# A change to a kernel

A Trainium2 kernel in Tile for eight cores. Each change is traced through the code before it is run; then its result is given, and at the end why.

## The inputs

From the reference program:

~~~python
D_MODEL = 1024
BATCH = 1
SEQ = 128
DEPTH = 1
DEC_BATCH = 1
DEC_SEQ = 256
PAST_LEN = 128
GRID_W = 64
D_CONV = D_MODEL
D_RNN = D_MODEL
N_RNN_HEADS = 8
RNN_HEAD_DIM = D_RNN // N_RNN_HEADS
CONV_MIX_W = 3
CONV_MIX_LEFT = 1
RNN_CONV_W = 4
RNN_CONV_LEFT = 2
RG_C = 8.0
N_GROUPS = 4
EXPERTS_PER_GROUP = 8
N_EXPERTS = N_GROUPS * EXPERTS_PER_GROUP
TOP_K = 2
D_EXPERT = 512
EPS = 1e-6
D_IN = 3 * D_CONV + 2 * D_RNN + 2 * D_MODEL
IN_SPLITS = (D_CONV, 2 * D_CONV, 3 * D_CONV, 3 * D_CONV + D_RNN, 3 * D_CONV + 2 * D_RNN,
             3 * D_CONV + 2 * D_RNN + D_MODEL)
F32 = jnp.float32
kernel_name = 'hybrid_conv_rglru_hmoe_diffusion_step'
~~~

The reference program's inputs, by name, type and shape, before any split over the cores:

~~~text
x_prompt: bfloat16 [1, 128, 1024]
x_sample: bfloat16 [1, 256, 1024]
state_rnn: bfloat16 [1, 1, 2, 1024]
c: bfloat16 [1, 1024]
c_ctx: bfloat16 [1024]
w_ada: bfloat16 [1, 1024, 6144]
b_ada: bfloat16 [1, 6144]
g_norm1: bfloat16 [1, 1024]
g_norm2: bfloat16 [1, 1024]
w_in: bfloat16 [1, 1024, 7168]
conv_w: bfloat16 [1, 3, 1024]
w_conv_out: bfloat16 [1, 1024, 1024]
rnn_conv_w: bfloat16 [1, 4, 1024]
rnn_conv_b: bfloat16 [1, 1024]
w_gate_a: bfloat16 [1, 2, 8, 128, 128]
b_gate_a: bfloat16 [1, 2, 1024]
w_gate_x: bfloat16 [1, 2, 8, 128, 128]
b_gate_x: bfloat16 [1, 2, 1024]
lam: bfloat16 [1, 2, 1024]
w_rnn_out: bfloat16 [1, 1024, 1024]
w_o: bfloat16 [1, 1024, 1024]
w_router_group: bfloat16 [1, 1024, 4]
b_router_group: bfloat16 [1, 4]
w_router_expert: bfloat16 [1, 1024, 32]
b_router_expert: bfloat16 [1, 32]
w1: bfloat16 [1, 32, 1024, 512]
w3: bfloat16 [1, 32, 1024, 512]
w2: bfloat16 [1, 32, 512, 1024]
g_final: bfloat16 [1024]
~~~

## The kernel

This version passes the check below. Parts that the changes do not touch are left out, as marked.

~~~python
import contextlib
import concourse.bass as bass
from concourse import mybir
F32 = mybir.dt.float32
BF = mybir.dt.bfloat16
F16 = mybir.dt.float16
I32 = mybir.dt.int32
ALU = mybir.AluOpType
ACT = mybir.ActivationFunctionType
AX = mybir.AxisListType
G = [list(range(8))]
EIGHT = ("core_a", "core_b", "hbm")
T = 384
CAP = 64
EPS = 1e-6
def input_shard_spec():
    last2 = (None, None, EIGHT)
    return {
        "c": (None, EIGHT),
        "c_ctx": (EIGHT,),
        "w_ada": (None, EIGHT, None),
        "conv_w": last2,
        "rnn_conv_w": last2,
        "rnn_conv_b": (None, EIGHT),
        "w_gate_a": (None, None, EIGHT, None, None),
        "w_gate_x": (None, None, EIGHT, None, None),
        "b_gate_a": last2,
        "b_gate_x": last2,
        "lam": last2,
        "state_rnn": (None, None, None, EIGHT),
        "w_conv_out": last2,
        "w_rnn_out": last2,
        "w_o": (None, EIGHT, None),
    }
def kernel(tc, ins, outs):
    nc = tc.nc
    V, P, PE, SP = nc.vector, nc.gpsimd, nc.tensor, nc.sync
    class InOrder:
        def __init__(self, eng):
            self.eng = eng
        def __getattr__(self, name):
            fn = getattr(self.eng, name)
            return lambda *a, **k: tc.keep_in_program_order(fn(*a, **k))
    S = InOrder(nc.scalar)
    with contextlib.ExitStack() as st:
        sb = st.enter_context(tc.sbuf_pool(name="sb", bufs=1))
        ps = st.enter_context(tc.psum_pool(name="ps", bufs=8))
        def tile(shape, dt, name):
            if name in OFF_E:
                return pe.tile(list(shape), dt, name=name, offset=OFF_E[name])
            if name in OFF_R:
                return pr.tile(list(shape), dt, name=name, offset=OFF_R[name])
            return sb.tile(list(shape), dt, name=name)
        pe = st.enter_context(tc.sbuf_pool(name="pe", bufs=1))
        pr = st.enter_context(tc.sbuf_pool(name="pr", bufs=1))
        OFF_E = {"x": 14336, "wadaB": 26624, "ZA": 34816, "H2": 34816,
# ... lines 57 to 61 left out
        OFF_R = {"thr": 0, "thi": 3072, "a": 6144, "a2": 9216, "u": 12288, "xp": 15360, "xc": 16160, "hf": 17696,
# ... lines 63 to 67 left out
        def dep(later, earlier, cls=mybir.DependencyClass.NoSync):
            tc.add_manual_dep(later.ins, earlier.ins.name,
                              mybir.DependencyInfo(cls, mybir.DependencyReason.DATA), reason="order")
        DEPTH = 4
        S.preload_act_table_set("natural_log_exp_and_others")
        prev = []
        def load(out, in_, small=False):
            d = SP.dma_start(out=out, in_=in_)
            if prev:
                dep(d, prev[-1])
            prev[:] = [d]
            if small:
                return d
            if len(last) >= DEPTH:
                dep(d, last[-DEPTH], mybir.DependencyClass.Sync)
            last.append(d)
            return d
        def bank(name):
            return ps.tile([128, 512], F32, name=name, tag="bank")
        pid = SP.partition_id()
        wz = sb.tile([128, 512], F16, name="wz")
        V.memset(wz[:], 0.0)
        def warm(n, mov=None, stat=None):
            p = bank("pw")
            m = wz[:, 0:128] if mov is None else mov
            s_ = wz[:, 0:128] if stat is None else stat
            for _ in range(n):
                PE.matmul(p[0:s_.shape[-1], 0:m.shape[-1]], s_, m, start=True, stop=True)
        warm(36)
        cT = tile([128, 2], BF, "cT")
        P.dma_start(out=cT[:, 0:1], in_=ins["c_ctx"][:].unsqueeze(1))
        P.dma_start(out=cT[:, 1:2], in_=ins["c"][0, :].unsqueeze(1))
        wada = tile([128, 2048], BF, "wada")
        load(wada[:, 0:1024], ins["w_ada"][0, :, 0:1024])
        load(wada[:, 1024:2048], ins["w_ada"][0, :, 1024:2048])
        x = tile([128, 3, 1024], BF, "x")
        load(x[:, 0, :], ins["x_prompt"][0])
        load(x[:, 1, :], ins["x_sample"][0, 0:128])
        load(x[:, 2, :], ins["x_sample"][0, 128:256])
        rows = tile([16, 128], BF, "rows")
        S.dma_start(out=rows[12:14, :], in_=ins["lam"][0])
        S.dma_start(out=rows[3:7, :], in_=ins["rnn_conv_w"][0])
        S.dma_start(out=rows[7:8, :], in_=ins["rnn_conv_b"][:, :])
        ident = tile([128, 128], F16, "ident")
        P.memset(ident[:], 1.0)
        P.affine_select(out=ident[:], in_=ident[:], compare_op=ALU.is_equal, fill=0.0, base=0,
                        pattern=[[-1, 128]], channel_multiplier=1)
        identb = tile([128, 128], BF, "identb")
# ... lines 116 to 119 left out
        P.memset(one1[:], 1.0)
        rowsA = tile([56, 128], BF, "rowsA")
        P.dma_start(out=rows[8:10, :], in_=ins["b_gate_a"][0])
        P.dma_start(out=rows[10:12, :], in_=ins["b_gate_x"][0])
        P.dma_start(out=rowsA[0:48, :], in_=ins["b_ada"][0, :].rearrange("(r j) -> r j", j=128))
        P.dma_start(out=rowsA[48:56, :], in_=ins["g_norm1"][0, :].rearrange("(r j) -> r j", j=128))
        P.dma_start(out=rows[0:3, :], in_=ins["conv_w"][0])
        P.dma_start(out=rows[14:16, :], in_=ins["state_rnn"][0, 0])
        def loadk(nm, key):
            a = tile([128, 8, 128], BF, nm)
            src = ins[key][0].rearrange("(k p) j -> p k j", p=128)
            for hh in range(2):
                load(a[:, 4 * hh:4 * hh + 4], src[:, 4 * hh:4 * hh + 4])
            return a
        win = {}
        wv = ins["w_in"][0]
# ... lines 136 to 142 left out
                wadaB = tile([128, 4096], BF, "wadaB")
# ... lines 144 to 164 left out
        w1, w3, w2 = [], [], []
        def load_expert(e, parts="132"):
            for nm, lst, kk in (("w1", w1, 8), ("w3", w3, 8), ("w2", w2, 4)):
                if nm[1] not in parts:
                    continue
                a = tile([128, kk, 4096 // kk], BF, f"{nm}_{e}")
                src = ins[nm][0, bass.ds(pid + 8 * e, 1)].rearrange("o (k p) j -> p (o k) j", p=128)
                for hh in range(4):
                    load(a[:, hh * kk // 4:(hh + 1) * kk // 4], src[:, hh * kk // 4:(hh + 1) * kk // 4])
                lst.append(a)
        load_expert(0)
        load_expert(1)
        ec = tile([128, 2], F32, "ec")
        S.activation(ec[:], cT[:], ACT.Exp, scale=-1.0)
        V.tensor_scalar_add(ec[:], ec[:], 1.0)
        V.reciprocal(ec[:], ec[:])
        sil = tile([128, 2], F32, "sil")
        V.tensor_mul(sil[:], ec[:], cT[:])
        s4 = tile([128, 4], F16, "s4")
        V.tensor_copy(s4[:, 0:2], sil[:])
        V.tensor_sub(s4[:, 2:4], sil[:], s4[:, 0:2])
        pa = bank("pa")
        for j in range(16):
            PE.matmul(pa[:, 4 * j:4 * j + 4], wada[:, 128 * j:128 * j + 128], s4[:], start=True, stop=True)
        m1s = tile([128, 32], F32, "m1s")
        V.tensor_reduce(m1s[:], pa[:, 0:64].rearrange("p (j h c) -> p j c h", h=2, c=2), AX.X, ALU.add)
        m1r = tile([128, 8, 32], F32, "m1r")
        with tc.collective(replica_groups=G, shared_outs=[m1r[:]], sems=1) as cc:
            n = cc.remote_dma_broadcast_einops(m1r[:], m1s[:], remote_sem=cc.sems[0], repeat="R p f -> S p R f")
            cc.wait_inc(cc.sems[0], n, acquire=[m1r[:]])
        rowsC = tile([16, 128], BF, "rowsC")
        P.dma_start(out=rowsC[0:8, :], in_=ins["g_norm2"][0, :].rearrange("(r j) -> r j", j=128))
        P.dma_start(out=rowsC[8:16, :], in_=ins["g_final"].rearrange("(r j) -> r j", j=128))
# ... lines 198 to 200 left out
        for t in range(3):
            junk = tile([128, 1024], F32, f"junk{t}")
            if t == 1:
                V.scalar_tensor_tensor(junk[:], x[:, t, :], 1.0, x[:, t, :], ALU.mult, ALU.mult, accum_out=ss[:, t:t + 1])
            else:
                S.activation(junk[:], x[:, t, :], ACT.Square, accum_out=ss[:, t:t + 1])
        S.activation(rstd[:], ss[:], ACT.Ln, bias=epsc[:, 0:1], scale=1.0 / 1024)
        S.activation(rstd[:], rstd[:], ACT.Exp, scale=-0.5)
        for t in range(3):
            V.tensor_scalar_mul(dhi[:, t, :], ident[:], rstd[:, t:t + 1])
        warm(12, wz[:, 0:256], s4[:])
        pb = bank("pb")
        PE.matmul(pb[:, 0:56], rowsA[:], identb[0:56, 0:56], start=True, stop=True)
        pA = tile([128, 72], F32, "pA")
        V.tensor_copy(pA[:, 0:56], pb[:, 0:56])
        pb2 = bank("pb2")
        PE.matmul(pb2[:, 0:16], rows[:], identb[0:16, 0:16], start=True, stop=True)
        par = tile([128, 16], F32, "par")
        V.tensor_copy(par[:], pb2[:, 0:16])
        hbias = tile([128, 4], F32, "hbias")
        V.tensor_scalar_mul(hbias[:], par[:, 8:12], 0.5)
        taps = tile([128, 7, 128], BF, "taps")
        for k in (3, 4, 5, 6, 0, 1, 2):
            P.tensor_scalar_mul(taps[:, k, :], identb[:], par[:, k:k + 1])
        lam = par[:, 12:14]
        la = tile([128, 2], F32, "la")
        S.activation(la[:], lam, ACT.Abs)
        ex = tile([128, 2], F32, "ex")
        S.activation(ex[:], la[:], ACT.Exp, scale=-1.0)
        up = tile([128, 2], F32, "up")
        V.tensor_scalar_add(up[:], ex[:], 1.0)
        lnu = tile([128, 2], F32, "lnu")
        S.activation(lnu[:], up[:], ACT.Ln)
        dd = tile([128, 2], F32, "dd")
        V.tensor_scalar(dd[:], up[:], -1.0, 1e-30, ALU.add, ALU.max)
        V.reciprocal(dd[:], dd[:])
        V.tensor_mul(lnu[:], lnu[:], ex[:])
        V.tensor_mul(lnu[:], lnu[:], dd[:])
        nsp = tile([128, 2], F32, "nsp")
        V.tensor_scalar(nsp[:], lam, -1.0, 0.0, ALU.mult, ALU.max)
        V.tensor_add(nsp[:], nsp[:], lnu[:])
        V.tensor_scalar_mul(nsp[:], nsp[:], -8.0)
        hnsp = tile([128, 2], F32, "hnsp")
        V.tensor_scalar_mul(hnsp[:], nsp[:], 0.5)
        S.preload_act_table_set("exp_and_others")
        xp = tile([128, 389], F16, "xp")
        P.memset(xp[:], 0.0)
        cvp = tile([128, 390], F16, "cvp")
        P.memset(cvp[:], 0.0)
        mod1 = tile([128, 16, 2], F32, "mod1")
        V.tensor_reduce(mod1[:].rearrange("p j c -> p (j c)"), m1r[:].rearrange("p r f -> p f r"), AX.X, ALU.add)
        V.tensor_add(mod1[:], mod1[:], pA[:, 0:16].unsqueeze(2).to_broadcast([128, 16, 2]))
        A1 = tile([128, 8, 2], F32, "A1")
        V.scalar_tensor_tensor(A1[:], mod1[:, 8:16, :], 1.0, pA[:, 48:56].unsqueeze(2).to_broadcast([128, 8, 2]),
                               ALU.add, ALU.mult)
        hT = [tile([128, T], F16, f"hT{k}") for k in range(8)]
        for k in range(8):
# ... lines 258 to 264 left out
            else:
                V.tensor_scalar(hT[k][:, 128:384], px[:, 128:384], A1[:, k, 1:2], mod1[:, k, 1:2], ALU.mult, ALU.add)
        def seg(s, p=None, k0=0, k1=8):
            if p is None:
                p = bank(f"u{s}")
            for k in range(k0, k1):
                PE.matmul(p[:, 0:T], win[s][:, k, :], hT[k][:], start=k == 0, stop=k == 7)
            return p
# ... lines 273 to 275 left out
        pc = seg(1, None, 0, 3)
        pxc = bank("pxc")
        for c0, s0, n_ in ((0, 0, 128), (128, 130, 256)):
            for k in range(4):
                PE.matmul(pxc[:, c0:c0 + n_], taps[:, 3 + k, :], xp[:, s0 + k:s0 + k + n_], start=k == 0, stop=k == 3)
        seg(1, pc, 3, 8)
        xc16 = tile([128, T], F16, "xc16")
        S.activation(xc16[:], pxc[:, 0:T], ACT.Identity, bias=par[:, 7:8])
        xc = tile([128, T], F32, "xc")
        V.tensor_scalar_add(xc[:], pxc[:, 0:T], par[:, 7:8])
        thr = tile([128, 2, T], F32, "thr")
        thi = tile([128, 2, T], F32, "thi")
# ... lines 288 to 291 left out
        hf = tile([128, T], F32, "hf")
        hb = tile([128, T], F32, "hb")
# ... lines 294 to 298 left out
        for d in range(2):
            S.activation(thr[:, d, :], pg["r", d][:, 0:T], ACT.Tanh, bias=hbias[:, d:d + 1], scale=0.5)
            S.activation(a[:, d, :], thr[:, d, :], ACT.Exp, bias=hnsp[:, d:d + 1], scale=hnsp[:, d:d + 1])
            S.activation(thi[:, d, :], pg["i", d][:, 0:T], ACT.Tanh, bias=hbias[:, 2 + d:3 + d], scale=0.5)
            V.tensor_mul(a2[:, d, :], a[:, d, :], a[:, d, :])
            V.tensor_scalar_min(a2[:, d, :], a2[:, d, :], 1.0)
            V.scalar_tensor_tensor(u[:, d, :], thi[:, d, :], 1.0, xc[:], ALU.add, ALU.mult)
        S.preload_act_table_set("sqrt_and_others")
        for d in range(2):
            S.activation(w[:, d, :], a2[:, d, :], ACT.Sqrt, bias=one1[:, 0:1], scale=-1.0)
        S.preload_act_table_set("exp_and_others")
        za = tile([128, T], F16, "za")
        cs = tile([128, T], F32, "cs")
        S.copy(cs[:], pc[:, 0:T])
        pv = seg(2)
        def grid(ap):
            return ap.rearrange("p (r c) -> p r c", r=4)
        V.tensor_mul(cvp[:, 1:129], pv[:, 0:128], cs[:, 0:128])
        V.tensor_mul(grid(cvp[:, 130:390])[:, :, 0:64], grid(pv[:, 128:384]), grid(cs[:, 128:384]))
        pbb = seg(0)
        bs = tile([128, T], F32, "bs")
        S.copy(bs[:], pbb[:, 0:T])
        pcv = bank("pcv")
        for k in range(3):
            PE.matmul(pcv[:, 0:128], taps[:, k, :], cvp[:, k:k + 128], start=k == 0, stop=k == 2)
        for k in range(3):
            PE.matmul(pcv[:, 128:384], taps[:, k, :], grid(cvp[:, 129:389])[:, :, k:k + 64] if k < 2 else
                      grid(cvp[:, 130:390])[:, :, 1:65], start=k == 0, stop=k == 2)
        V.tensor_mul(za[:], bs[:], pcv[:, 0:T])
        pa2 = bank("pa2")
        for j in range(32):
            PE.matmul(pa2[:, 4 * j:4 * j + 4], wadaB[:, 128 * j:128 * j + 128], s4[:], start=True, stop=True)
        m2s = tile([128, 64], F32, "m2s")
        V.tensor_reduce(m2s[:], pa2[:, 0:128].rearrange("p (j h c) -> p j c h", h=2, c=2), AX.X, ALU.add)
        m2r = tile([128, 8, 64], F32, "m2r")
        with tc.collective(replica_groups=G, shared_outs=[m2r[:]], sems=1) as cc:
            n = cc.remote_dma_broadcast_einops(m2r[:], m2s[:], remote_sem=cc.sems[0], repeat="R p f -> S p R f")
            cc.wait_inc(cc.sems[0], n, acquire=[m2r[:]])
        mod2 = tile([128, 4, 8, 2], F32, "mod2")
        V.tensor_reduce(mod2[:].rearrange("p s k c -> p (s k c)"), m2r[:].rearrange("p r f -> p f r"), AX.X, ALU.add)
        V.tensor_add(mod2[:], mod2[:], pA[:, 16:48].rearrange("p (s k) -> p s k", k=8).unsqueeze(3).to_broadcast([128, 4, 8, 2]))
        pbc = bank("pbc")
        PE.matmul(pbc[:, 0:16], rowsC[:], identb[0:16, 0:16], start=True, stop=True)
        V.tensor_copy(pA[:, 56:72], pbc[:, 0:16])
        A2 = tile([128, 8, 2], F32, "A2")
        V.scalar_tensor_tensor(A2[:], mod2[:, 2], 1.0, pA[:, 56:64].unsqueeze(2).to_broadcast([128, 8, 2]),
                               ALU.add, ALU.mult)
        V.tensor_scalar_mul(mod2[:, 0], mod2[:, 0], 0.5)
        def expand(src, name, dt=F32):
            o = tile([128, 8, 48], dt, name)
            P.tensor_copy(o[:, :, 0:16], src[:, :, 0:1].to_broadcast([128, 8, 16]))
            P.tensor_copy(o[:, :, 16:48], src[:, :, 1:2].to_broadcast([128, 8, 32]))
            return o
# ... lines 352 to 357 left out
        Bh = expand(B2hh[:], "Bh", F16)
        Bl = expand(B2l[:], "Bl", F16)
        g2e = expand(mod2[:, 3], "g2e")
        ZA = tile([128, 8, T], F16, "ZA")
        with tc.collective(replica_groups=G, shared_outs=[ZA[:]], sems=1) as cc:
            n = cc.remote_dma_broadcast_einops(ZA[:], za[:], remote_sem=cc.sems[0], repeat="R p f -> S p R f")
            cc.wait_inc(cc.sems[0], n, acquire=[ZA[:]])
        pgr = seg(4)
        g2 = tile([128, T], F32, "g2")
        ge = tile([128, T], F32, "ge")
        S.activation(g2[:], pgr[:, 0:T], ACT.Square)
        V.tensor_scalar(g2[:], g2[:], 0.044715, 1.0, ALU.mult, ALU.add)
        V.tensor_mul(g2[:], g2[:], pgr[:, 0:T])
        S.activation(g2[:], g2[:], ACT.Tanh, scale=0.7978845608028654)
        V.scalar_tensor_tensor(ge[:], g2[:], 1.0, pgr[:, 0:T], ALU.add, ALU.mult)
        for d in range(2):
            V.scalar_tensor_tensor(u[:, d, :], u[:, d, :], 0.5, w[:, d, :], ALU.mult, ALU.mult)
            if d == 0:
                V.tensor_tensor_scan(hf[:, 0:128], a[:, 0, 0:128], u[:, 0, 0:128], 0.0, ALU.mult, ALU.add)
                V.tensor_tensor_scan(hf[:, 128:384], a[:, 0, 128:384], u[:, 0, 128:384], par[:, 14:15], ALU.mult, ALU.add)
            else:
                V.tensor_tensor_scan(hb[:, 127::-1], a[:, 1, 127::-1], u[:, 1, 127::-1], 0.0, ALU.mult, ALU.add)
                V.tensor_tensor_scan(hb[:, 383:127:-1], a[:, 1, 383:127:-1], u[:, 1, 383:127:-1], par[:, 15:16],
                                     ALU.mult, ALU.add)
        zb = tile([128, 386], F16, "zb")
        S.copy(zb[:, 384:385], hf[:, 127:128])
        S.copy(zb[:, 385:386], hb[:, 0:1])
        hs = tile([128, T], F32, "hs")
        V.tensor_add(hs[:], hf[:], hb[:])
        V.scalar_tensor_tensor(zb[:, 0:T], hs[:], 0.5, ge[:], ALU.mult, ALU.mult)
        ZB = tile([128, 8, 386], F16, "ZB")
        with tc.collective(replica_groups=G, shared_outs=[ZB[:]], sems=1) as cc:
            n = cc.remote_dma_broadcast_einops(ZB[:], zb[:], remote_sem=cc.sems[0], repeat="R p f -> S p R f")
            cc.wait_inc(cc.sems[0], n, acquire=[ZB[:]])
        pma = seg(5)
        sa = tile([128, T], F32, "sa")
        S.activation(sa[:], pma[:, 0:T], ACT.Tanh, scale=0.5)
        pmb = seg(6)
        sbm = tile([128, T], F32, "sbm")
        S.activation(sbm[:], pmb[:, 0:T], ACT.Tanh, scale=0.5)
        S.preload_act_table_set("natural_log_exp_and_others")
        tri = tile([128, 128], BF, "tri")
        P.memset(tri[:], 1.0)
        P.affine_select(out=tri[:], in_=tri[:], compare_op=ALU.is_gt, fill=0.0, base=0,
                        pattern=[[1, 128]], channel_multiplier=-1)
        onesb = tile([128, 128], BF, "onesb")
        P.memset(onesb[:], 1.0)
        iota = tile([128, CAP], F16, "iota")
        P.iota(iota[:], pattern=[[1, CAP]], base=1, channel_multiplier=0, allow_small_or_imprecise_dtypes=True)
        pya = bank("pya")
        for R in range(8):
            PE.matmul(pya[:, 0:T], wco[:, R, :], ZA[:, R, :], start=R == 0, stop=R == 7)
        V.scalar_tensor_tensor(sa[:], sa[:], 1.0, pya[:, 0:T], ALU.add, ALU.mult)
        pyb = bank("pyb")
        for R in range(8):
            PE.matmul(pyb[:, 0:T], wro[:, R, :], ZB[:, R, 0:T], start=R == 0, stop=R == 7)
        V.scalar_tensor_tensor(sbm[:], sbm[:], 1.0, pyb[:, 0:T], ALU.add, ALU.mult)
        mx = tile([128, 8, 3, 16], F16, "mx")
        V.tensor_add(mx[:].rearrange("p s t i -> p t s i"), sa[:].rearrange("p (t s i) -> p t s i", t=3, s=8),
                     sbm[:].rearrange("p (t s i) -> p t s i", t=3, s=8))
        XS = tile([128, 8, 8, 48], F16, "XS")
        for k in range(8):
            pm = bank("pm")
            PE.matmul(pm[:, 0:T], wo[:, 128 * k:128 * k + 128], mx[:].rearrange("p s t i -> p (s t i)"), start=True, stop=True)
            src = pm[:, 0:T].rearrange("p (s t) -> p s t", s=8)
            if k % 2:
                S.copy(XS[:, :, k], src)
            else:
                V.tensor_copy(XS[:, :, k], src)
        XR = tile([128, 8, T], F16, "XR")
        with tc.collective(replica_groups=G, shared_outs=[XR[:]], sems=1) as cc:
            n = cc.remote_dma_broadcast_einops(XR[:], XS[:].rearrange("p s k t -> p s (k t)"),
                                               remote_sem=cc.sems[0], rearrange="R p S f -> S p R f")
            cc.wait_inc(cc.sems[0], n, acquire=[XR[:]])
        pxo = bank("pxo")
        for k in range(8):
# ... lines 434 to 442 left out
        wrv = wr[:, :, 4:36].rearrange("p k (g s) -> p k s g", s=8)
        def router(pt_, hi, lo, last):
            for c0, c1, get in ((0, 4, lambda k: wr[:, k, 0:4]), (4, 36, lambda k: wrv[:, k])):
                for k in range(8):
                    PE.matmul(pt_[0:48, c0:c1], hi[:, k, :], get(k), start=k == 0, stop=False)
                    PE.matmul(pt_[0:48, c0:c1], lo[:, k, :], get(k), start=False, stop=k == 7 and not last)
                if last:
                    bview = br[:, 0:4] if c0 == 0 else br[:, 4:36].rearrange("o (g s) -> o s g", s=8)
                    PE.matmul(pt_[0:48, c0:c1], onesb[0:1, 0:48], bview, start=False, stop=True)
        prb = bank("prb")
        router(prb, Bh, Bl, True)
        RB = tile([48, 36], F32, "RB")
        S.copy(RB[:], prb[0:48, 0:36])
        pst = bank("pst")
        for d in range(2):
            PE.matmul(pst[0:8, 128 * d:128 * d + 128], ZB[:, :, 384 + d], ident[:], start=True, stop=True)
        sto = tile([8, 2, 128], BF, "sto")
        S.copy(sto[:].rearrange("r d j -> r (d j)"), pst[0:8, 0:256])
        S.dma_start(out=outs[2][0, 0].rearrange("d (r j) -> r d j", j=128), in_=sto[:])
        warm(10, XS[:, 0].rearrange("p k t -> p (k t)"))
        pm = bank("pm")
        for R in range(8):
            PE.matmul(pm[:, 0:T], ident[:], XR[:, R, :], start=R == 0, stop=R == 7)
        load_expert(2, "13")
        load_expert(3, "13")
        for e in (2, 3):
            w2.append(tile([128, 4, 1024], BF, f"w2_{e}"))
        for n_ in range(2):
            for e in (2, 3):
                src = ins["w2"][0, bass.ds(pid + 8 * e, 1)].rearrange("o (k p) j -> p (o k) j", p=128)
                for hh in range(2):
                    load(w2[e][:, 2 * hh:2 * hh + 2, 512 * n_:512 * n_ + 512],
                         src[:, 2 * hh:2 * hh + 2, 512 * n_:512 * n_ + 512])
        def f(t):
            return t[:].rearrange("p k t -> p (k t)")
        x2 = tile([128, 8, 48], F32, "x2")
        V.tensor_mul(f(x2), pm[:, 0:384], f(g1e))
        V.tensor_add(f(x2), f(x2), f(xT))
        sq = tile([128, 8, 48], BF, "sq")
        S.activation(f(sq), f(x2), ACT.Square)
        h2 = tile([128, 8, 48], F32, "h2")
        V.tensor_mul(f(h2), f(x2), f(A2e))
        h2h = tile([128, 8, 48], F16, "h2h")
# ... lines 486 to 496 left out
        for hh in range(2):
            pt = bank("pt")
            for k in range(4):
                PE.matmul(pt[0:48, 128 * k:128 * k + 128], h2h[:, 4 * hh + k, :], ident[:], start=True, stop=True)
            pts.append(pt)
        prt = bank("prt")
        router(prt, h2h, h2l, False)
        warm(14, f(h2h))
        for hh in range(2):
            V.scalar_tensor_tensor(h2t[:, 512 * hh:512 * hh + 512], pts[hh][0:48, :], rs2[:, 0:1],
                                   B2t[:, 512 * hh:512 * hh + 512], ALU.mult, ALU.add)
        H2 = tile([128, 3, 1024], F16, "H2")
        L = tile([48, 36], F32, "L")
        V.scalar_tensor_tensor(L[:], prt[0:48, 0:36], rs2[:, 0:1], RB[:], ALU.mult, ALU.add)
        gmax = tile([48, 2], F32, "gmax")
        V.tensor_reduce(gmax[:, 0:1], L[:, 0:4], AX.X, ALU.max)
# ... lines 513 to 539 left out
        GT = tile([128, 3, 4], F32, "GT")
        with tc.collective(replica_groups=G, shared_outs=[H2[:], GT[:]], sems=2) as cc:
# ... lines 542 to 545 left out
            for t in range(3):
                n1 += cc.remote_dma_broadcast_einops(GT[:, t, :], gt[16 * t:16 * t + 16, :], remote_sem=cc.sems[1],
                                                     rearrange="R i (S g) -> S (R i) g")
            cc.wait_inc(cc.sems[1], n1, acquire=[GT[:]])
            cc.wait_inc(cc.sems[0], n0, acquire=[H2[:]])
        mk = tile([128, 3, 4], BF, "mk")
        V.tensor_scalar(mk[:], GT[:], 0.0, None, ALU.is_gt)
# ... lines 553 to 566 left out
        V.tensor_add(ctot[:], cum[:, 1], mk[:, 2])
        PE.matmul(pcnt[0:1, 0:4], onesb[:, 0:1], ctot[:], start=True, stop=True)
        cmax = tile([1, 1], F32, "cmax")
        V.tensor_reduce(cmax[:], pcnt[0:1, 0:4], AX.X, ALU.max)
        ci = tile([1, 1], I32, "ci")
        V.tensor_copy(ci[:], cmax[:])
        YS = tile([128, 2, 8, 4, 3, 16], F16, "YS")
        YX = tile([128, 8, 8, 48], F16, "YX")
        P.memset(YX[:].rearrange("p k s t -> p (k s t)"), 0.0)
        v16 = tile([128, 12], F16, "v16")
        oh = tile([128, 3, 4, CAP], F16, "oh")
        ohg = tile([128, 3, 4, CAP], F16, "ohg")
        hg = tile([128, 8, 4, CAP], F16, "hg")
        og = tile([128, 2, T], F16, "og")
        Y = tile([128, 2, 1024], F16, "Y")
        zts = [tile([128, 2, 4, CAP], BF, f"zt{q}") for q in range(2)]
        sls = [tile([128, 256], F32, f"sl{eo}") for eo in range(2)]
        def gather():
            V.tensor_copy(v16[:], vf)
            V.tensor_tensor(oh[:].rearrange("p t e s -> p (t e) s"),
# ... lines 587 to 590 left out
            for k in range(8):
# ... lines 592 to 597 left out
                else:
                    V.tensor_copy(hg[:, k].rearrange("p e s -> p (e s)"), pgt[:, 0:256])
        def scatter(q):
            pog = bank("pog")
            for t in range(3):
                PE.matmul(pog[:, 128 * t:128 * t + 128], ohg[:, t, 2 * q:2 * q + 2].rearrange("p e s -> p (e s)"),
                          ident[:], start=True, stop=True)
            V.tensor_copy(og[:, q, :], pog[:, 0:T])
        def hidden(e):
            q, eo = divmod(e, 2)
            ph = bank("ph")
            for wi, ww in ((0, w1[e]), (1, w3[e])):
                for ff in range(4):
                    for k in range(8):
                        PE.matmul(ph[:, 256 * wi + 64 * ff:256 * wi + 64 * ff + 64],
                                  ww[:, k, 128 * ff:128 * ff + 128], hg[:, k, e, :],
                                  start=k == 0, stop=k == 7)
            S.activation(sls[eo][:], ph[:, 0:256], ACT.Silu)
            V.tensor_mul(zts[q][:, eo].rearrange("p f s -> p (f s)"), sls[eo][:], ph[:, 256:512])
        def down(q, n_):
            py = bank("py")
            for ff in range(4):
                for eo in range(2):
                    PE.matmul(py[64 * eo:64 * eo + 64, :], zts[q][:, eo, ff, :],
                              w2[2 * q + eo][:, ff, 512 * n_:512 * n_ + 512], start=ff == 0, stop=ff == 3)
            V.tensor_copy(Y[:, q, 512 * n_:512 * n_ + 256], py[:, 0:256])
            S.copy(Y[:, q, 512 * n_ + 256:512 * n_ + 512], py[:, 256:512])
        def combine(k, extra=False):
            pc_ = bank("pc_")
            for q in range(2):
                PE.matmul(pc_[:, 0:T], Y[:, q, 128 * k:128 * k + 128], og[:, q, :], start=q == 0, stop=q == 1 and not extra)
            if extra:
                PE.matmul(pc_[:, 0:T], ident[:], YX[:, k].rearrange("p s t -> p (s t)"), start=False, stop=True)
            return pc_[:, 0:T]
# ... lines 632 to 663 left out
        YR = tile([128, 2, 8, 192], F16, "YR")
# ... lines 665 to 667 left out
        with tc.collective(replica_groups=G, shared_outs=[YR[:]], sems=2) as cc:
            for n_ in range(2):
                down(1, n_)
                for j in range(4):
                    k = 4 * n_ + j
                    src = combine(k, extra=bool(k % 2)).rearrange("p (t s i) -> p s t i", t=3, s=8)
                    if k % 2:
                        S.copy(YS[:, n_, :, j], src)
                    else:
                        V.tensor_add(YS[:, n_, :, j], src, YX[:, k].rearrange("p s t -> p (s t)").rearrange(
                            "p (t s i) -> p s t i", t=3, s=8))
                n = cc.remote_dma_broadcast_einops(YR[:, n_], YS[:, n_].rearrange("p s k t i -> p s (k t i)"),
                                                   remote_sem=cc.sems[n_], rearrange="R p S f -> S p R f")
                cc.wait_inc(cc.sems[n_], n, acquire=[YR[:, n_]])
                pyr = bank("pyr")
                for R in range(8):
                    PE.matmul(pyr[:, 0:192], ident[:], YR[:, n_, R, :], start=R == 0, stop=R == 7)
                h = slice(192 * n_, 192 * n_ + 192)
                ks = slice(4 * n_, 4 * n_ + 4)
                V.tensor_mul(f(x3)[:, h], pyr[:, 0:192], f(g2e)[:, h])
                V.tensor_add(f(x3)[:, h], f(x3)[:, h], f(x2)[:, h])
                S.activation(f(sq)[:, h], f(x3)[:, h], ACT.Square)
                for k in range(4 * n_, 4 * n_ + 4):
                    PE.matmul(pn[0:48, 0:1], sq[:, k, :], onesb[:, 0:1], start=k == 0, stop=k == 7)
                V.tensor_mul(o16[:, ks], x3[:, ks], pA[:, 64 + 4 * n_:68 + 4 * n_].unsqueeze(2).to_broadcast([128, 4, 48]))
# ... lines 693 to 695 left out
        ot = tile([48, 1024], BF, "ot")
        for hh in range(2):
# ... lines 698 to 700 left out
            if hh:
                S.activation(ot[:, 512:1024], po[0:48, :], ACT.Copy, scale=rs3[:, 0:1])
            else:
                V.tensor_scalar_mul(ot[:, 0:512], po[0:48, :], rs3[:, 0:1])
        O = tile([128, 3, 1024], BF, "O")
        with tc.collective(replica_groups=G, shared_outs=[O[:]], sems=1) as cc:
            n = 0
            for t in range(3):
                n += cc.remote_dma_broadcast_einops(O[:, t, :], ot[16 * t:16 * t + 16, :], remote_sem=cc.sems[0],
                                                    repeat="R i f -> S (R i) f")
            cc.wait_inc(cc.sems[0], n, acquire=[O[:]])
        SP.dma_start(out=outs[0][0], in_=O[:, 0, :])
        SP.dma_start(out=outs[1][0].rearrange("(t p) d -> p t d", p=128), in_=O[:, 1:3, :])
~~~

## The check

Each version is built for the chip and then run in the instruction-level simulator with its race detector on. The run must end, and the outputs must be finite and agree with the reference within bounds. A version can fail by a data race, a semaphore race, a deadlock, NaN or inf, wrong values, a read of memory that it has not written, or a refusal by the build. The simulator fills memory that was never written with NaN and refuses most reads of bytes that still belong to an earlier tile. Tile gives a tile its slot at its first write; tiles of one tag take their slots in the order in which the code first writes them, while other ready work may be reordered; a deadlock over slots is found when the kernel is built.

## Change 1, to the kernel above

~~~diff
--- before.py
+++ after.py
@@ -1,6 +1,7 @@
 import contextlib
 import concourse.bass as bass
 from concourse import mybir
+from concourse.libnrt import PhysicalAddress, get_dma_mask_from_physical, logical_to_physical_core_id
 F32 = mybir.dt.float32
 BF = mybir.dt.bfloat16
 F16 = mybir.dt.float16
@@ -11,6 +12,7 @@
 G = [list(range(8))]
 EIGHT = ("core_a", "core_b", "hbm")
 T = 384
+NARMS = 256
 CAP = 64
 EPS = 1e-6
 def input_shard_spec():
@@ -104,8 +106,9 @@
         load(x[:, 0, :], ins["x_prompt"][0])
         load(x[:, 1, :], ins["x_sample"][0, 0:128])
         load(x[:, 2, :], ins["x_sample"][0, 128:256])
-        rows = tile([16, 128], BF, "rows")
-        S.dma_start(out=rows[12:14, :], in_=ins["lam"][0])
+        rows = tile([14, 128], BF, "rows")
+        lamc = tile([128, 2], BF, "lamc")
+        S.dma_start(out=lamc[:], in_=ins["lam"][0].rearrange("d j -> j d"))
         S.dma_start(out=rows[3:7, :], in_=ins["rnn_conv_w"][0])
         S.dma_start(out=rows[7:8, :], in_=ins["rnn_conv_b"][:, :])
         ident = tile([128, 128], F16, "ident")
@@ -124,7 +127,7 @@
         P.dma_start(out=rowsA[0:48, :], in_=ins["b_ada"][0, :].rearrange("(r j) -> r j", j=128))
         P.dma_start(out=rowsA[48:56, :], in_=ins["g_norm1"][0, :].rearrange("(r j) -> r j", j=128))
         P.dma_start(out=rows[0:3, :], in_=ins["conv_w"][0])
-        P.dma_start(out=rows[14:16, :], in_=ins["state_rnn"][0, 0])
+        P.dma_start(out=rows[12:14, :], in_=ins["state_rnn"][0, 0])
         def loadk(nm, key):
             a = tile([128, 8, 128], BF, nm)
             src = ins[key][0].rearrange("(k p) j -> p k j", p=128)
@@ -176,6 +179,11 @@
         load_expert(1)
         ec = tile([128, 2], F32, "ec")
         S.activation(ec[:], cT[:], ACT.Exp, scale=-1.0)
+        lam = lamc[:]
+        la = tile([128, 2], F32, "la")
+        S.activation(la[:], lam, ACT.Abs)
+        ex = tile([128, 2], F32, "ex")
+        S.activation(ex[:], la[:], ACT.Exp, scale=-1.0)
         V.tensor_scalar_add(ec[:], ec[:], 1.0)
         V.reciprocal(ec[:], ec[:])
         sil = tile([128, 2], F32, "sil")
@@ -183,6 +191,10 @@
         s4 = tile([128, 4], F16, "s4")
         V.tensor_copy(s4[:, 0:2], sil[:])
         V.tensor_sub(s4[:, 2:4], sil[:], s4[:, 0:2])
+        up = tile([128, 2], F32, "up")
+        V.tensor_scalar_add(up[:], ex[:], 1.0)
+        lnu = tile([128, 2], F32, "lnu")
+        S.activation(lnu[:], up[:], ACT.Ln)
         pa = bank("pa")
         for j in range(16):
             PE.matmul(pa[:, 4 * j:4 * j + 4], wada[:, 128 * j:128 * j + 128], s4[:], start=True, stop=True)
@@ -208,29 +220,6 @@
         S.activation(rstd[:], rstd[:], ACT.Exp, scale=-0.5)
         for t in range(3):
             V.tensor_scalar_mul(dhi[:, t, :], ident[:], rstd[:, t:t + 1])
-        warm(12, wz[:, 0:256], s4[:])
-        pb = bank("pb")
-        PE.matmul(pb[:, 0:56], rowsA[:], identb[0:56, 0:56], start=True, stop=True)
-        pA = tile([128, 72], F32, "pA")
-        V.tensor_copy(pA[:, 0:56], pb[:, 0:56])
-        pb2 = bank("pb2")
-        PE.matmul(pb2[:, 0:16], rows[:], identb[0:16, 0:16], start=True, stop=True)
-        par = tile([128, 16], F32, "par")
-        V.tensor_copy(par[:], pb2[:, 0:16])
-        hbias = tile([128, 4], F32, "hbias")
-        V.tensor_scalar_mul(hbias[:], par[:, 8:12], 0.5)
-        taps = tile([128, 7, 128], BF, "taps")
-        for k in (3, 4, 5, 6, 0, 1, 2):
-            P.tensor_scalar_mul(taps[:, k, :], identb[:], par[:, k:k + 1])
-        lam = par[:, 12:14]
-        la = tile([128, 2], F32, "la")
-        S.activation(la[:], lam, ACT.Abs)
-        ex = tile([128, 2], F32, "ex")
-        S.activation(ex[:], la[:], ACT.Exp, scale=-1.0)
-        up = tile([128, 2], F32, "up")
-        V.tensor_scalar_add(up[:], ex[:], 1.0)
-        lnu = tile([128, 2], F32, "lnu")
-        S.activation(lnu[:], up[:], ACT.Ln)
         dd = tile([128, 2], F32, "dd")
         V.tensor_scalar(dd[:], up[:], -1.0, 1e-30, ALU.add, ALU.max)
         V.reciprocal(dd[:], dd[:])
@@ -243,6 +232,20 @@
         hnsp = tile([128, 2], F32, "hnsp")
         V.tensor_scalar_mul(hnsp[:], nsp[:], 0.5)
         S.preload_act_table_set("exp_and_others")
+        warm(8, None, s4[:])
+        pb = bank("pb")
+        PE.matmul(pb[:, 0:56], rowsA[:], identb[0:56, 0:56], start=True, stop=True)
+        pA = tile([128, 72], F32, "pA")
+        V.tensor_copy(pA[:, 0:56], pb[:, 0:56])
+        pb2 = bank("pb2")
+        PE.matmul(pb2[:, 0:14], rows[:], identb[0:14, 0:14], start=True, stop=True)
+        par = tile([128, 14], F32, "par")
+        V.tensor_copy(par[:], pb2[:, 0:14])
+        hbias = tile([128, 4], F32, "hbias")
+        V.tensor_scalar_mul(hbias[:], par[:, 8:12], 0.5)
+        taps = tile([128, 7, 128], BF, "taps")
+        for k in (3, 4, 5, 6, 0, 1, 2):
+            (V if k > 2 else P).tensor_scalar_mul(taps[:, k, :], identb[:], par[:, k:k + 1])
         xp = tile([128, 389], F16, "xp")
         P.memset(xp[:], 0.0)
         cvp = tile([128, 390], F16, "cvp")
@@ -281,6 +284,8 @@
         seg(1, pc, 3, 8)
         xc16 = tile([128, T], F16, "xc16")
         S.activation(xc16[:], pxc[:, 0:T], ACT.Identity, bias=par[:, 7:8])
+        cs = tile([128, T], F32, "cs")
+        S.copy(cs[:], pc[:, 0:T])
         xc = tile([128, T], F32, "xc")
         V.tensor_scalar_add(xc[:], pxc[:, 0:T], par[:, 7:8])
         thr = tile([128, 2, T], F32, "thr")
@@ -303,21 +308,24 @@
             V.tensor_mul(a2[:, d, :], a[:, d, :], a[:, d, :])
             V.tensor_scalar_min(a2[:, d, :], a2[:, d, :], 1.0)
             V.scalar_tensor_tensor(u[:, d, :], thi[:, d, :], 1.0, xc[:], ALU.add, ALU.mult)
+        pv = seg(2)
+        pbb = seg(0)
+        bs = tile([128, T], F32, "bs")
+        S.copy(bs[:], pbb[:, 0:T])
         S.preload_act_table_set("sqrt_and_others")
         for d in range(2):
             S.activation(w[:, d, :], a2[:, d, :], ACT.Sqrt, bias=one1[:, 0:1], scale=-1.0)
         S.preload_act_table_set("exp_and_others")
+        pa2 = bank("pa2")
+        for j in range(32):
+            PE.matmul(pa2[:, 4 * j:4 * j + 4], wadaB[:, 128 * j:128 * j + 128], s4[:], start=True, stop=True)
+        m2s = tile([128, 64], F32, "m2s")
+        V.tensor_reduce(m2s[:], pa2[:, 0:128].rearrange("p (j h c) -> p j c h", h=2, c=2), AX.X, ALU.add)
         za = tile([128, T], F16, "za")
-        cs = tile([128, T], F32, "cs")
-        S.copy(cs[:], pc[:, 0:T])
-        pv = seg(2)
         def grid(ap):
             return ap.rearrange("p (r c) -> p r c", r=4)
         V.tensor_mul(cvp[:, 1:129], pv[:, 0:128], cs[:, 0:128])
         V.tensor_mul(grid(cvp[:, 130:390])[:, :, 0:64], grid(pv[:, 128:384]), grid(cs[:, 128:384]))
-        pbb = seg(0)
-        bs = tile([128, T], F32, "bs")
-        S.copy(bs[:], pbb[:, 0:T])
         pcv = bank("pcv")
         for k in range(3):
             PE.matmul(pcv[:, 0:128], taps[:, k, :], cvp[:, k:k + 128], start=k == 0, stop=k == 2)
@@ -325,15 +333,48 @@
             PE.matmul(pcv[:, 128:384], taps[:, k, :], grid(cvp[:, 129:389])[:, :, k:k + 64] if k < 2 else
                       grid(cvp[:, 130:390])[:, :, 1:65], start=k == 0, stop=k == 2)
         V.tensor_mul(za[:], bs[:], pcv[:, 0:T])
-        pa2 = bank("pa2")
-        for j in range(32):
-            PE.matmul(pa2[:, 4 * j:4 * j + 4], wadaB[:, 128 * j:128 * j + 128], s4[:], start=True, stop=True)
-        m2s = tile([128, 64], F32, "m2s")
-        V.tensor_reduce(m2s[:], pa2[:, 0:128].rearrange("p (j h c) -> p j c h", h=2, c=2), AX.X, ALU.add)
         m2r = tile([128, 8, 64], F32, "m2r")
         with tc.collective(replica_groups=G, shared_outs=[m2r[:]], sems=1) as cc:
             n = cc.remote_dma_broadcast_einops(m2r[:], m2s[:], remote_sem=cc.sems[0], repeat="R p f -> S p R f")
             cc.wait_inc(cc.sems[0], n, acquire=[m2r[:]])
+        ZA = tile([128, 8, T], F16, "ZA")
+        with tc.collective(replica_groups=G, shared_outs=[ZA[:]], sems=1) as cc:
+            n = cc.remote_dma_broadcast_einops(ZA[:], za[:], remote_sem=cc.sems[0], repeat="R p f -> S p R f")
+            cc.wait_inc(cc.sems[0], n, acquire=[ZA[:]])
+        pgr = seg(4)
+        g2 = tile([128, T], F32, "g2")
+        ge = tile([128, T], F32, "ge")
+        S.activation(g2[:], pgr[:, 0:T], ACT.Square)
+        V.tensor_scalar(g2[:], g2[:], 0.044715, 1.0, ALU.mult, ALU.add)
+        V.tensor_mul(g2[:], g2[:], pgr[:, 0:T])
+        S.activation(g2[:], g2[:], ACT.Tanh, scale=0.7978845608028654)
+        V.scalar_tensor_tensor(ge[:], g2[:], 1.0, pgr[:, 0:T], ALU.add, ALU.mult)
+        for d in range(2):
+            V.scalar_tensor_tensor(u[:, d, :], u[:, d, :], 0.5, w[:, d, :], ALU.mult, ALU.mult)
+            if d == 0:
+                V.tensor_tensor_scan(hf[:, 0:128], a[:, 0, 0:128], u[:, 0, 0:128], 0.0, ALU.mult, ALU.add)
+                V.tensor_tensor_scan(hf[:, 128:384], a[:, 0, 128:384], u[:, 0, 128:384], par[:, 12:13], ALU.mult, ALU.add)
+            else:
+                V.tensor_tensor_scan(hb[:, 127::-1], a[:, 1, 127::-1], u[:, 1, 127::-1], 0.0, ALU.mult, ALU.add)
+                V.tensor_tensor_scan(hb[:, 383:127:-1], a[:, 1, 383:127:-1], u[:, 1, 383:127:-1], par[:, 13:14],
+                                     ALU.mult, ALU.add)
+        zb = tile([128, 386], F16, "zb")
+        S.copy(zb[:, 384:385], hf[:, 127:128])
+        S.copy(zb[:, 385:386], hb[:, 0:1])
+        hs = tile([128, T], F32, "hs")
+        V.tensor_add(hs[:], hf[:], hb[:])
+        V.scalar_tensor_tensor(zb[:, 0:T], hs[:], 0.5, ge[:], ALU.mult, ALU.mult)
+        ZB = tile([128, 8, 386], F16, "ZB")
+        with tc.collective(replica_groups=G, shared_outs=[ZB[:]], sems=1) as cc:
+            n = cc.remote_dma_broadcast_einops(ZB[:], zb[:], remote_sem=cc.sems[0], repeat="R p f -> S p R f")
+            cc.wait_inc(cc.sems[0], n, acquire=[ZB[:]])
+        pma = seg(5)
+        sa = tile([128, T], F32, "sa")
+        S.activation(sa[:], pma[:, 0:T], ACT.Tanh, scale=0.5)
+        pmb = seg(6)
+        sbm = tile([128, T], F32, "sbm")
+        S.activation(sbm[:], pmb[:, 0:T], ACT.Tanh, scale=0.5)
+        S.preload_act_table_set("natural_log_exp_and_others")
         mod2 = tile([128, 4, 8, 2], F32, "mod2")
         V.tensor_reduce(mod2[:].rearrange("p s k c -> p (s k c)"), m2r[:].rearrange("p r f -> p f r"), AX.X, ALU.add)
         V.tensor_add(mod2[:], mod2[:], pA[:, 16:48].rearrange("p (s k) -> p s k", k=8).unsqueeze(3).to_broadcast([128, 4, 8, 2]))
@@ -358,44 +399,8 @@
         Bh = expand(B2hh[:], "Bh", F16)
         Bl = expand(B2l[:], "Bl", F16)
         g2e = expand(mod2[:, 3], "g2e")
-        ZA = tile([128, 8, T], F16, "ZA")
-        with tc.collective(replica_groups=G, shared_outs=[ZA[:]], sems=1) as cc:
-            n = cc.remote_dma_broadcast_einops(ZA[:], za[:], remote_sem=cc.sems[0], repeat="R p f -> S p R f")
-            cc.wait_inc(cc.sems[0], n, acquire=[ZA[:]])
-        pgr = seg(4)
-        g2 = tile([128, T], F32, "g2")
-        ge = tile([128, T], F32, "ge")
-        S.activation(g2[:], pgr[:, 0:T], ACT.Square)
-        V.tensor_scalar(g2[:], g2[:], 0.044715, 1.0, ALU.mult, ALU.add)
-        V.tensor_mul(g2[:], g2[:], pgr[:, 0:T])
-        S.activation(g2[:], g2[:], ACT.Tanh, scale=0.7978845608028654)
-        V.scalar_tensor_tensor(ge[:], g2[:], 1.0, pgr[:, 0:T], ALU.add, ALU.mult)
-        for d in range(2):
-            V.scalar_tensor_tensor(u[:, d, :], u[:, d, :], 0.5, w[:, d, :], ALU.mult, ALU.mult)
-            if d == 0:
-                V.tensor_tensor_scan(hf[:, 0:128], a[:, 0, 0:128], u[:, 0, 0:128], 0.0, ALU.mult, ALU.add)
-                V.tensor_tensor_scan(hf[:, 128:384], a[:, 0, 128:384], u[:, 0, 128:384], par[:, 14:15], ALU.mult, ALU.add)
-            else:
-                V.tensor_tensor_scan(hb[:, 127::-1], a[:, 1, 127::-1], u[:, 1, 127::-1], 0.0, ALU.mult, ALU.add)
-                V.tensor_tensor_scan(hb[:, 383:127:-1], a[:, 1, 383:127:-1], u[:, 1, 383:127:-1], par[:, 15:16],
-                                     ALU.mult, ALU.add)
-        zb = tile([128, 386], F16, "zb")
-        S.copy(zb[:, 384:385], hf[:, 127:128])
-        S.copy(zb[:, 385:386], hb[:, 0:1])
-        hs = tile([128, T], F32, "hs")
-        V.tensor_add(hs[:], hf[:], hb[:])
-        V.scalar_tensor_tensor(zb[:, 0:T], hs[:], 0.5, ge[:], ALU.mult, ALU.mult)
-        ZB = tile([128, 8, 386], F16, "ZB")
-        with tc.collective(replica_groups=G, shared_outs=[ZB[:]], sems=1) as cc:
-            n = cc.remote_dma_broadcast_einops(ZB[:], zb[:], remote_sem=cc.sems[0], repeat="R p f -> S p R f")
-            cc.wait_inc(cc.sems[0], n, acquire=[ZB[:]])
-        pma = seg(5)
-        sa = tile([128, T], F32, "sa")
-        S.activation(sa[:], pma[:, 0:T], ACT.Tanh, scale=0.5)
-        pmb = seg(6)
-        sbm = tile([128, T], F32, "sbm")
-        S.activation(sbm[:], pmb[:, 0:T], ACT.Tanh, scale=0.5)
-        S.preload_act_table_set("natural_log_exp_and_others")
+        YX = tile([128, 8, 8, 48], F16, "YX")
+        P.memset(YX[:].rearrange("p k s t -> p (k s t)"), 0.0)
         tri = tile([128, 128], BF, "tri")
         P.memset(tri[:], 1.0)
         P.affine_select(out=tri[:], in_=tri[:], compare_op=ALU.is_gt, fill=0.0, base=0,
@@ -404,10 +409,13 @@
         P.memset(onesb[:], 1.0)
         iota = tile([128, CAP], F16, "iota")
         P.iota(iota[:], pattern=[[1, CAP]], base=1, channel_multiplier=0, allow_small_or_imprecise_dtypes=True)
+        wm = wz[:]
+        warm(6, wm, zb[:, 0:128])
         pya = bank("pya")
         for R in range(8):
             PE.matmul(pya[:, 0:T], wco[:, R, :], ZA[:, R, :], start=R == 0, stop=R == 7)
         V.scalar_tensor_tensor(sa[:], sa[:], 1.0, pya[:, 0:T], ALU.add, ALU.mult)
+        warm(4, wm, ZA[:, 0, 0:128])
         pyb = bank("pyb")
         for R in range(8):
             PE.matmul(pyb[:, 0:T], wro[:, R, :], ZB[:, R, 0:T], start=R == 0, stop=R == 7)
@@ -415,6 +423,7 @@
         mx = tile([128, 8, 3, 16], F16, "mx")
         V.tensor_add(mx[:].rearrange("p s t i -> p t s i"), sa[:].rearrange("p (t s i) -> p t s i", t=3, s=8),
                      sbm[:].rearrange("p (t s i) -> p t s i", t=3, s=8))
+        warm(5, wm, ZB[:, 0, 0:128])
         XS = tile([128, 8, 8, 48], F16, "XS")
         for k in range(8):
             pm = bank("pm")
@@ -458,8 +467,7 @@
             PE.matmul(pst[0:8, 128 * d:128 * d + 128], ZB[:, :, 384 + d], ident[:], start=True, stop=True)
         sto = tile([8, 2, 128], BF, "sto")
         S.copy(sto[:].rearrange("r d j -> r (d j)"), pst[0:8, 0:256])
-        S.dma_start(out=outs[2][0, 0].rearrange("d (r j) -> r d j", j=128), in_=sto[:])
-        warm(10, XS[:, 0].rearrange("p k t -> p (k t)"))
+        warm(10, wm, XS[:, 0, 7, 0:48])
         pm = bank("pm")
         for R in range(8):
             PE.matmul(pm[:, 0:T], ident[:], XR[:, R, :], start=R == 0, stop=R == 7)
@@ -475,6 +483,7 @@
                          src[:, 2 * hh:2 * hh + 2, 512 * n_:512 * n_ + 512])
         def f(t):
             return t[:].rearrange("p k t -> p (k t)")
+        warm(8, wm, XR[:, 0, 0:128])
         x2 = tile([128, 8, 48], F32, "x2")
         V.tensor_mul(f(x2), pm[:, 0:384], f(g1e))
         V.tensor_add(f(x2), f(x2), f(xT))
@@ -501,7 +510,7 @@
             pts.append(pt)
         prt = bank("prt")
         router(prt, h2h, h2l, False)
-        warm(14, f(h2h))
+        warm(12, wm, h2h[:, 0, :])
         for hh in range(2):
             V.scalar_tensor_tensor(h2t[:, 512 * hh:512 * hh + 512], pts[hh][0:48, :], rs2[:, 0:1],
                                    B2t[:, 512 * hh:512 * hh + 512], ALU.mult, ALU.add)
@@ -571,8 +580,6 @@
         ci = tile([1, 1], I32, "ci")
         V.tensor_copy(ci[:], cmax[:])
         YS = tile([128, 2, 8, 4, 3, 16], F16, "YS")
-        YX = tile([128, 8, 8, 48], F16, "YX")
-        P.memset(YX[:].rearrange("p k s t -> p (k s t)"), 0.0)
         v16 = tile([128, 12], F16, "v16")
         oh = tile([128, 3, 4, CAP], F16, "oh")
         ohg = tile([128, 3, 4, CAP], F16, "ohg")
@@ -676,12 +683,14 @@
                     else:
                         V.tensor_add(YS[:, n_, :, j], src, YX[:, k].rearrange("p s t -> p (s t)").rearrange(
                             "p (t s i) -> p s t i", t=3, s=8))
+                warm(9, wm, YS[:, n_, 0, 3].rearrange("p t i -> p (t i)"))
                 n = cc.remote_dma_broadcast_einops(YR[:, n_], YS[:, n_].rearrange("p s k t i -> p s (k t i)"),
                                                    remote_sem=cc.sems[n_], rearrange="R p S f -> S p R f")
                 cc.wait_inc(cc.sems[n_], n, acquire=[YR[:, n_]])
                 pyr = bank("pyr")
                 for R in range(8):
                     PE.matmul(pyr[:, 0:192], ident[:], YR[:, n_, R, :], start=R == 0, stop=R == 7)
+                warm(5, wm, YR[:, n_, 0, 0:128])
                 h = slice(192 * n_, 192 * n_ + 192)
                 ks = slice(4 * n_, 4 * n_ + 4)
                 V.tensor_mul(f(x3)[:, h], pyr[:, 0:192], f(g2e)[:, h])
@@ -704,10 +713,21 @@
                 V.tensor_scalar_mul(ot[:, 0:512], po[0:48, :], rs3[:, 0:1])
         O = tile([128, 3, 1024], BF, "O")
         with tc.collective(replica_groups=G, shared_outs=[O[:]], sems=1) as cc:
-            n = 0
-            for t in range(3):
-                n += cc.remote_dma_broadcast_einops(O[:, t, :], ot[16 * t:16 * t + 16, :], remote_sem=cc.sems[0],
-                                                    repeat="R i f -> S (R i) f")
-            cc.wait_inc(cc.sems[0], n, acquire=[O[:]])
-        SP.dma_start(out=outs[0][0], in_=O[:, 0, :])
-        SP.dma_start(out=outs[1][0].rearrange("(t p) d -> p t d", p=128), in_=O[:, 1:3, :])
+            for arm in tc.SwitchCoreId([mybir.EngineType.Pool], n=NARMS):
+                rank = arm.logical % 8
+                base = arm.logical % 128 - rank
+                def phys(r):
+                    return logical_to_physical_core_id(base + r, arm.node_id_4 & 1, trn_type="TRN2")
+                home = PhysicalAddress.from_phys(phys(0))
+                cc.remote_dma_fused([bass.RemoteDMATransfer(
+                    dma_engine_mask=get_dma_mask_from_physical(arm.pa.phys, phys(0)),
+                    pieces=[([ot[16 * t:16 * t + 16, :]],
+                             [bass.Dst(O[16 * rank:16 * rank + 16, t, :], rid=home.rid, pnc=home.pnc,
+                                       write_sem=cc.sems[0].sem)]) for t in range(3)])])
+                if rank == 0:
+                    n = sum(bin(get_dma_mask_from_physical(phys(r), phys(0))).count("1") for r in range(8))
+                    cc.wait_inc(cc.sems[0], n, acquire=[O[:]])
+        S.dma_start(out=outs[2][0, 0].rearrange("d (r j) -> r d j", j=128), in_=sto[:])
+        with tc.If(pid == 0):
+            SP.dma_start(out=outs[0][0], in_=O[:, 0, :])
+            SP.dma_start(out=outs[1][0].rearrange("(t p) d -> p t d", p=128), in_=O[:, 1:3, :])
~~~

### Trace

1. Hunks in order.
- The import adds three physical-core helpers, and `NARMS = 256` is new.
- `rows` shrinks to [14,128]. `lamc` [128,2] BF is loaded transposed from `lam`. The `state_rnn` rows move from 14:16 to 12:14.
- `la`, `ex`, `up` and `lnu` move ahead of `pa`. The `pb`/`pb2`/`par`/`hbias`/`taps` block moves behind `hnsp`, `par` becomes [128,14], and four taps move to the Vector engine.
- `cs` moves before `thr`. `pv`, `pbb` and `bs` move before the square roots, and `pa2`/`m2s` move before `cvp` is filled.
- The ZA and ZB collectives, the scans and the gates move before the `mod2` block. The `YX` memset moves before `tri`.
- Warm-up matmuls with stationary operands `s4`, `zb`, `ZA`, `ZB`, `XS`, `XR`, `h2h`, `YS` and `YR` are added or changed.
- The final `O` exchange becomes a fused remote DMA to one home core. The state store moves to the end. `outs[0]` and `outs[1]` are stored under `tc.If(pid == 0)`.

2. Rows. The writes are 0:3 `conv_w`, 3:7 `rnn_conv_w`, 7:8 bias, 8:10 and 10:12 gate biases, and 12:14 state. All 14 rows are written.
`PE.matmul(pb2[:, 0:14], rows[:], identb[0:14, 0:14]...)` contracts 14 partitions and gives [128,14]. `par[:, 0:14]` copies exactly those columns.
Is an old index left over? The scans read `par[:, 12:13]` and `par[:, 13:14]`, the new state columns. `hbias` reads 8:12, the taps read 0:7, and `xc` reads 7:8. `lam` no longer comes from `par`. The indices agree.

3. `lamc`. The source "d j -> j d" gives [128,2] with element strides 1 and 128, and the destination is [128,2]. Is a strided last dimension refused? The Trainium skill's DMA page says such a pattern lowers to one descriptor per element. That makes 256 short ones, far below 65,535 per engine, so it is slow but within the descriptor limit. `lamc[j,d]` equals the old `par[j,12+d]`, BF read directly instead of widened first, so the values are unchanged.
The S queue issues this DMA before the `Abs` that reads it, and the wait on data is a tile dependency. `Abs`, `Exp` and `Ln` run under the preloaded `natural_log_exp_and_others`; the switch to `exp_and_others` still follows `lnu`.

4. Moved parameter block. Who needs `pA` or `par` between the old and new place? The printed lines there use `dd`, `up`, `lnu`, `ex`, `lam`, `nsp` and `hnsp`, all from `lamc`. The first later use of `pA` is `mod1`, after the block. `taps` is read by `pxc`, also after it. `V.tensor_scalar_mul(taps[:, k, :], identb[:], par[:, k:k + 1])` has SBUF operands with a per-partition scalar, which the Vector engine takes.

5. PSUM banks, eight slots. Around the moved segments the order is `pc`, `pxc`, four `pg` banks, `pv`, `pbb`, `pa2`, `pcv`. The sixth allocation completes the gates, `pv` is the seventh and `pbb` the eighth.
Does `pa2` wait forever as the ninth? It can take the bank of `pc`, whose reader `S.copy(cs[:], pc[:, 0:T])` now sits before the tanh loop, and that copy needs the finished `seg(1, pc, 3, 8)` and comes behind `xc16` on S. `pxc` is freed by `xc16` and `xc`, and the `pg` banks by the tanh activations. `bs` follows the tanh loop on S and waits on `pbb`, already allotted. No cycle follows.

6. S order and tables. `bs` is a copy before the sqrt set. `Square` and `Tanh` of `g2`, `sa` and `sbm` come after `preload_act_table_set("exp_and_others")`; `natural_log_exp_and_others` follows `sbm`. Each printed function has a covering set active at its place.
`w` is written by Sqrt before `V.scalar_tensor_tensor` multiplies `u` by it, ahead of the scans. `hf`, `hb`, `ge` and `zb` have their producers above them. `m2s` is complete before its broadcast, and `mod2` still reads `m2r` after the acquire.

7. Fixed offsets. Could `cs`, `bs`, `ZA` or `YX` overlay a live tile at its new, earlier first write? `OFF_E` and `OFF_R` are partly left out. The printed entries put `wadaB` at 26624 with 8192 bytes, ending at 34816 where `ZA` begins. `H2` shares the 34816 offset with `ZA`, but the last `ZA` reads, `pya` and the new warm-up, precede `H2`. `thr` through `xc` tile without overlap from 0 to 17696 (3072 each up to `xp`). For `cs`, `bs` and `YX` no printed offset exists, so this remains open, neither closed nor a fault.

8. Warm-ups. `wm = wz[:]` is [128,512] F16, zeroed at the start, so the output is 512 fp32, one bank. The stationary slices are `s4` 4 columns, `zb`/`ZA`/`ZB`/`XR`/`YR` 128, `XS[:, 0, 7, 0:48]` 48, `h2h[:, 0, :]` 48, and `YS[:, n_, 0, 3]` 3·16 = 48. All are F16.
Are they written before the read? For n_=0, `YS[:, 0, :, 3]` comes from k=3; for n_=1 from k=7, both by `S.copy` above the warm. `YR[:, n_]` is read after its `wait_inc` acquire. `zb` is complete after the multiply into 0:T. The `pw` bank has no reader, so it is free after its matmuls, and the results are discarded.
The late `XR` warm comes after `pm` has been allotted, needs one more bank, and no printed line holds the others.

9. `YX` memset. Its first readers, `combine` with `extra` and the `V.tensor_add`, come later; lines 632 to 663 are left out. An earlier zero is as good as a later one, provided the bytes are its own (step 7). Pool writes SBUF only, so the engine is legal.

10. Final exchange. For core r, `rank` = r and `base` = logical%128 − rank. For logical 0, 5 and 127: rank 0 base 0; rank 5 base 0; rank 7 base 120. So `phys(0)` is the first core of each group of eight.
Each sender writes `O[16*rank:16*rank+16, t, :]` from `ot[16*t:16*t+16, :]`, three pieces of [16,1024]. Ranks 0 to 7 cover partitions 0 to 127 for t = 0, 1, 2. The old pattern "(R i)" put row i of rank R at 16R+i, the same layout.

11. Semaphore count. Each core sends one transfer with the mask for (own phys, `phys(0)`). The home waits for the sum of the mask popcounts over r = 0..7, its own transfer included. If each engine in a mask adds one after its last piece, the total is exact. The Trainium skill says each participating engine's last descriptor is a strongly ordered +1, and does not say how a fused transfer of three pieces counts. The code's `bin(...).count("1")` fits that rule.
Can another increment meet this wait? `cc.sems[0]` is the only semaphore that this collective asks for (`sems=1`), and inside it only this transfer names it, with one wait at the full total.
Cores of other ranks have no wait, and no increment arrives there, so no wait can hang on them.

12. Home read. `tc.If(pid == 0)` guards both SP reads of `O`. `pid` also indexes experts `pid + 8 * e`, so it runs 0 to 7 and 0 is rank 0. On that core the Pool arm waits and acquires `O[:]`; SP's reads follow through the tile dependency. On the seven others `O` is not written, and the guarded loads do not run, so no unwritten byte is read.

13. Outputs on ranks 1 to 7. `outs[0]` and `outs[1]` are written only at home. Would a comparison meet unwritten outputs? The check text speaks of the outputs agreeing, and no printed line states which core's copy is taken. Core 0's copy is complete. This is the largest open question beside step 7.

14. State store. `S.dma_start` of `sto` now sits at the end. `sto` is its own named tile, written by `S.copy`, with no printed later writer. The data arrives unchanged on every core.

15. Weighing. No printed line breaks an index, a bank order, a table set or a semaphore total. The riskiest new access is the home core's SP read of `O`, closed by `cc.wait_inc(cc.sems[0], n, acquire=[O[:]])` with n counted over all eight senders. Remaining doubt lies in the unseen offsets (a wait, and possibly a slot deadlock, if `cs` or `YX` overlays a live tile) and in outputs missing on seven cores. The forecast is a pass with moderate confidence.

Verdict before the run: it passes the check (chance of passing: 66 in 100).

### Result

The version passed the check.

## Why change 1 passed

A near version read memory that it had not written, or went out of bounds:

~~~text
concourse.bass_interp.WorkerFailure: Worker process crashed during simulation: 2 (exit code 1), 3 (exit code 1), 4 (exit code 1), 5 (exit code 1), 7 (exit code 1)
Worker 2 raised RuntimeError: Attempt to read data for sbuf tensor O_2154 (id: 168) accessed memory that's potentially conflicting with
- YX_647 (line 54, id: 106)
(The other workers' errors are in this exception's `raised`, and on stderr.)
~~~

From that version to this one:

~~~diff
--- before.py
+++ after.py
@@ -729,4 +729,5 @@
                     cc.wait_inc(cc.sems[0], n, acquire=[O[:]])
         S.dma_start(out=outs[2][0, 0].rearrange("d (r j) -> r d j", j=128), in_=sto[:])
-        SP.dma_start(out=outs[0][0], in_=O[:, 0, :])
-        SP.dma_start(out=outs[1][0].rearrange("(t p) d -> p t d", p=128), in_=O[:, 1:3, :])
+        with tc.If(pid == 0):
+            SP.dma_start(out=outs[0][0], in_=O[:, 0, :])
+            SP.dma_start(out=outs[1][0].rearrange("(t p) d -> p t d", p=128), in_=O[:, 1:3, :])
~~~

The change could most easily have broken at the new final exchange. Every sender now pushes its rows only to the first core of its group (`home = PhysicalAddress.from_phys(phys(0))`), and `cc.wait_inc(cc.sems[0], n, acquire=[O[:]])` stands under `if rank == 0`. On ranks 1 to 7 no data reaches `O`, and their arms announce no count for it.

The line that keeps this right is `with tc.If(pid == 0):` around the two `SP.dma_start` reads of `O`. The near version differs only there: it stored `O` on every core. Workers 2, 3, 4, 5 and 7 crashed, and worker 2's message says that the read of `O_2154` met bytes potentially conflicting with `YX_647`. `O` reuses space that an earlier tile held, and on that core nothing had written `O` since. The rule comes from the check text and the message: most reads of bytes that still belong to an earlier tile are refused, as this read of `O` was. With the guard, the read runs only on the core that receives all eight senders' rows.

By default `wait_inc` executes nothing. It declares the count, and the home core's later SP reads of `O`, named in `acquire=`, wait for it. The passing kernel before the change needed no guard, because its broadcast filled `O` on every core and each core acquired it.

On a chip. No chip run of this version is shown, and a pass in the simulator leaves that open.

The trace in hindsight. The forecast was right. Step 12 decided it: the guard keeps SP's reads of `O` to the home core.

One statement there is false in mechanism. Step 12 says "the Pool arm waits and acquires `O[:]`"; `cc.wait_inc` by default executes nothing and holds no engine, and the SP reads themselves wait for the count. Step 11's "Cores of other ranks have no wait, and no increment arrives there" is false as well: a count announced in one arm is waited for after the join and at the end of the kernel, and on the other ranks the join pads the semaphore up to it, which is why nothing hangs there.

The result settles the doubt of step 7 about unseen offsets for `cs`, `bs` and `YX`, and that of step 13 about outputs missing on seven cores, as far as the check goes. It also settles for the simulator step 11's condition that the mask popcounts give the announced total. Steps 7 and 9 rested on left-out lines, and step 11 on an unconfirmed count for a fused transfer.

To carry over. When an all-core broadcast becomes a send to one home core, check that every later read of the received tile runs only on that core, since elsewhere its bytes may still belong to an earlier tile.
